# A change to a kernel

A Trainium2 kernel in raw Bass. Each change is traced through the code before it is run; then its result is given, and at the end why.

## The inputs

From the reference program:

~~~python
D_MODEL = 1024
BATCH = 1
SEQ = 1024
DEPTH = 1
DEC_BATCH = 8
DEC_SEQ = 8
PAST_LEN = 8192
PAGE_SIZE = 128
MIX_WIDTH = D_MODEL
WIDTH_A = MIX_WIDTH // 2
WIDTH_B = MIX_WIDTH - WIDTH_A
CHUNK = 128
HEADS_A = 8
HEAD_DIM_A = WIDTH_A // HEADS_A
POOL_WINDOWS = (2, 4, 8, 16)
POOL_GROUPS = len(POOL_WINDOWS)
POOL_GROUP_DIM = WIDTH_B // POOL_GROUPS
POOL_HIST = max(POOL_WINDOWS) - 1
PROJ_WIDTH = 2 * WIDTH_A + WIDTH_B
N_MEM = 256
X_HEADS = 4
X_HEAD_DIM = D_MODEL // X_HEADS
N_EXPERT_GROUPS = 4
EXPERTS_PER_GROUP = 4
N_EXPERTS = N_EXPERT_GROUPS * EXPERTS_PER_GROUP
TOP_K_INNER = 2
D_EXPERT = D_MODEL // 4
EPS = 1e-6
kernel_name = "hymba_gmlp_pool_hmoe_step"
~~~

The reference program's inputs, by name, type and shape:

~~~text
x_prompt: float32 [1, 1024, 1024]
x_sample: float32 [8, 8, 1024]
cache_mem_k: float32 [1, 8, 256, 4, 256]
cache_mem_v: float32 [1, 8, 256, 4, 256]
state_pool: float32 [1, 8, 15, 512]
mem_prompt: float32 [1, 256, 1024]
g_mix: float32 [1, 1024]
w_in: float32 [1, 1024, 1536]
g_v: float32 [1, 512]
w_s: float32 [1, 8, 128, 128]
b_s: float32 [1, 8, 128]
w_pool: float32 [1, 4, 128, 128]
s_pool: float32 [1, 512]
w_out: float32 [1, 1024, 1024]
g_mem: float32 [1024]
g_xattn: float32 [1, 1024]
w_xq: float32 [1, 1024, 1024]
w_xk: float32 [1, 1024, 1024]
w_xv: float32 [1, 1024, 1024]
w_xo: float32 [1, 1024, 1024]
g_ffn: float32 [1, 1024]
w_group: float32 [1, 1024, 4]
b_group: float32 [1, 4]
w_router: float32 [1, 1024, 16]
b_router: float32 [1, 16]
w_gate: float32 [1, 16, 1024, 256]
w_up: float32 [1, 16, 1024, 256]
w_down: float32 [1, 16, 256, 1024]
g_final: float32 [1024]
~~~

## The kernel

This version passes the check below. Parts that the changes do not touch are left out, as marked.

~~~python
from contextlib import ExitStack
import numpy as np
import concourse.bass as bass
from concourse import mybir
F32 = mybir.dt.float32
I32 = mybir.dt.int32
BF16 = mybir.dt.bfloat16
F32R = mybir.dt.float32r
ALU = mybir.AluOpType
ACT = mybir.ActivationFunctionType
AX_X = mybir.AxisListType.X
ds = bass.ds
P = 128
D = 1024
KC = D // P
SEQ = 1024
NB, NL = 8, 8
ROWS_S = NB * NL
NT = SEQ // P + 1
TS = NT - 1
WA = 512
HA, DHA = 8, 64
# ... lines 23 to 26 left out
MC = NM // P
# ... lines 28 to 39 left out
XG = 3
DONE = 3
XS = 6
NLP = P // 4
EARLY = EG
# ... lines 45 to 91 left out
def front_stage(nc, io, keep, base, x1_dram, kt_dram, vt_dram):
    sem = Sems(nc, keep["all"], "f")
    def at(n, s, kb, d=F32):
        return nc.alloc_sbuf_tensor_at("f_" + n, s, d, offset=base + int(kb * KB))
    ps, ident, nhalf, gcol = keep["ps"], keep["ident"], keep["nhalf"], keep["gcol"]
    SLAB = [P, KC, 512]
    win_raw = [at(f"win_raw{i}", SLAB, 32 * i) for i in range(3)]
    win_l = [at(f"win_l{i}", SLAB, 32 * i, F32R) for i in range(3)]
    win_h = [at(f"win_h{i}", SLAB, 32 * i + 16, F32R) for i in range(3)]
    rg_raw = [at(f"rg_raw{i}", SLAB, 96 + 32 * i) for i in range(2)]
    rg_l = [at(f"rg_l{i}", SLAB, 96 + 32 * i, F32R) for i in range(2)]
# ... lines 103 to 109 stand in the diff
    poolT = at("poolT", [P, WA], W + 36)
    wsT = at("wsT", [P, HA, P], W + 38)
# ... lines 112 to 121 stand in the diff
    kT = [at(f"kT{m}", [P, KC, P], W + 4 + 4 * m) for m in range(MC)]
    gmem, gmix = gcol[:, 0:KC], gcol[:, KC:2 * KC]
    rg_src = [io["w_xk"][0], io["w_xk"][1], io["w_xv"][0], io["w_xv"][1], io["w_out"][0], io["w_out"][1]]
    PLACE = [(rg_raw[0], rg_h[0], rg_l[0]), (rg_raw[1], rg_h[1], rg_l[1]), (win_raw[2], win_h[2], win_l[2]),
             (rg_raw[0], rg_h[0], rg_l[0]), (rg_raw[1], rg_h[1], rg_l[1]), (rg_raw[0], rg_h[0], rg_l[0])]
    c_ld, m_ld, wk0_ld, win_ld = sem("c_ld"), sem("m_ld", MC), sem("wk0_ld", 2), sem("win_ld", 3)
    rg_ld, x_ld, mix_ld, band_ld = sem("rg_ld", 2), sem("x_ld", 3), sem("mix_ld"), sem("band_ld")
    rhi_ok, rlo_ok, whi_ok, wlo_ok = (sem(n) for n in ("rhi_ok", "rlo_ok", "whi_ok", "wlo_ok"))
    const_ok, kv_ps, nat_ok, kT_ps, kT_ok = (sem(n) for n in ("const_ok", "kv_ps", "nat_ok", "kT_ps", "kT_ok"))
    k_st, v_st, kT_st, vT_ps, vT_ok = sem("k_st"), sem("v_st", 2), sem("kT_st"), sem("vT_ps"), sem("vT_ok")
    (sq_ok, r_ok, tr_ps, hTh_ok, hT_ok, v_ps, z_ps, u_ps, vg_ok, vsq_ok, vr_ok, v_ok, z_ok,
     u_ok, pool_ps, mix_ps, mixed_ok, poolT_ok, a_ok, y_ps, aT_ps, yh_ok, ah_ok, y_ok, aT_ok, out_ps, x1_ok) = (
        sem(n) for n in ("sq_ok", "r_ok", "tr_ps", "hTh_ok", "hT_ok", "v_ps", "z_ps",
                         "u_ps", "vg_ok", "vsq_ok", "vr_ok", "v_ok", "z_ok", "u_ok", "pool_ps", "mix_ps", "mixed_ok",
                         "poolT_ok", "a_ok", "y_ps", "aT_ps", "yh_ok", "ah_ok", "y_ok", "aT_ok", "out_ps", "x1_ok"))
    x1_st, cv_st, smp_st = sem("x1_st", 3), sem("cv_st"), sem("smp_st")
    WIN = (1, 2, 0)
    ORD = [TS] + list(range(TS))
# ... lines 140 to 149 stand in the diff
            for m in range(MC):
                sp.wait_ge(nat_ok, MC * h + m + 1)
                sp.dma_start(io["mem_k"][m * P:(m + 1) * P, h * 512:(h + 1) * 512], nat[m][h][:, :]).then_inc(k_st, 16)
        def store_v(h):
# ... lines 154 to 170 stand in the diff
                         (gv[:, :], io["g_v"].to_broadcast([P, WA])), (bias[:, :, :], io["bias"]),
                         (mixed[:, :], io["s_pool"].to_broadcast([P, WA])), (z[1][:, :], io["hist"])):
            sp.dma_start(dst, src).then_inc(mix_ld, 16)
        store_k(0)
        sp.wait_ge(kv_ps, 4)
        sp.dma_start(flat(rg_raw[1]), rg_src[4]).then_inc(rg_ld[1], 16)
        store_k(1)
        for m in range(MC):
            sp.wait_ge(kT_ok, m + 1)
            sp.dma_start(kt_dram[:, :, m * P:(m + 1) * P], kT[m][:, :, :]).then_inc(kT_st, 16)
        sp.wait_ge(kv_ps, 6)
        load_win(2)
        store_v(0)
# ... lines 184 to 203 stand in the diff
                sp.dma_start(band[:, :, :], io["band"][:, 1]).then_inc(band_ld, 16)
            if s >= TS:
                start_attention(sp, s - TS)
            sp.wait_ge(x1_ok, 2 * s)
# ... lines 208 to 213 stand in the diff
            sp.wait_ge(x1_st[b], 16 * len(range(b, NT, 3)))
        sp.wait_ge(k_st, 16 * (2 * MC + 1))
# ... lines 216 to 219 left out
    def pool_program(pool):
        pool.memset(ident[:, :], 0.0).then_inc(const_ok, 1)
        pool.memset(nhalf[:, :], -0.5).then_inc(const_ok, 1)
        pool.wait_ge(const_ok, 2)
        pool.affine_select(out=ident[:, :], in_=ident[:, :], compare_op=ALU.not_equal, fill=1.0, base=0,
                           pattern=[[-1, P]], channel_multiplier=1).then_inc(const_ok, 1)
        def rms(c, n, width, ok):
            pool.tensor_scalar(st[:, c + 1:c + 2], st[:, c:c + 1], 1.0 / width, EPS, ALU.mult, ALU.add).then_inc(ok, 1)
            pool.wait_ge(ok, 2 * n + 1)
            pool.tensor_tensor(st[:, c + 2:c + 3], st[:, c + 1:c + 2], nhalf[:, :], ALU.pow).then_inc(ok, 1)
        for m in range(MC):
            pool.wait_ge(sq_ok, m + 1)
            rms(4 * m, m, D, r_ok)
        def x_rms(s):
            pool.wait_ge(sq_ok, MC + s + 1)
            if s >= 2:
                pool.wait_ge(vg_ok, s - 1)
# ... lines 237 to 241 left out
        pool.affine_select(out=wsTs[:, :, :], in_=wsTs[:, :, :], compare_op=ALU.is_ge, fill=0.0, base=0,
                           pattern=[[0, HA], [1, ROWS_S]], channel_multiplier=-1).then_inc(const_ok, 1)
        pool.tensor_tensor(w_pool[:, :, :].rearrange("p g n -> p (g n)"), w_pool[:, :, :].rearrange("p g n -> p (g n)"),
                           mixed[:, :], ALU.mult).then_inc(const_ok, 1)
        pool.affine_select(out=wsT[:, :, :], in_=wsT[:, :, :], compare_op=ALU.is_ge, fill=0.0, base=0,
                           pattern=[[0, HA], [1, P]], channel_multiplier=-1).then_inc(const_ok, 1)
        for s in range(NT):
            if s + 1 < NT:
                x_rms(s + 1)
            pool.wait_ge(vsq_ok, s + 1)
            if s >= 1:
                pool.wait_ge(v_ok, s)
            rms(16, s, WA, vr_ok)
            if s == TS or s == 0:
# ... lines 256 to 259 left out
                if s:
                    pool.dma_start(io["pool_p"], z[s % 2][P - HIST:P, :]).then_inc(smp_st, 16)
# ... lines 262 to 274 stand in the diff
            act.wait_ge(win_ld[i], 32 if i == 2 else 16)
# ... lines 276 to 287 stand in the diff
            act.wait_ge(r_ok, 2 * m + 2)
            if n >= 4:
                act.wait_ge(kT_ps, m + 1)
                act.wait_ge(k_st, 16 * 2 * MC)
# ... lines 292 to 315 stand in the diff
        hi_slab(2)
        square(0)
        hi_win(0)
        natural(2, KVB[2])
# ... lines 320 to 330 stand in the diff
            if s == NT:
                start_attention(act)
            if s >= 1:
# ... lines 334 to 338 left out
                act.copy(poolT[:, :], ps[:, 6, :]).then_inc(poolT_ok, 1)
            if s < NT:
# ... lines 341 to 349 left out
                act.activation(v[:, :], ps[:, 3, :], ACT.Gelu_apprx_tanh, scale=xr(s)).then_inc(vg_ok, 1)
                act.wait_ge(vg_ok, s + 1)
# ... lines 352 to 358 stand in the diff
                act.wait_ge(y_ps, s)
                if s >= 2:
                    act.wait_ge(out_ps, 2 * (s - 1))
                act.copy(cTh[:, KC // 2:KC, :], turned(6)).then_inc(yh_ok, 1)
                act.wait_ge(aT_ps, s)
                act.copy(cTh[:, 0:KC // 2, :], turned(5)).then_inc(ah_ok, 1)
            if s < NT:
                act.wait_ge(u_ps, s + 1)
                if s == 0:
                    act.wait_ge(v_st[1], 16 * MC)
                act.activation(u[:, :], ps[:, 2, :], ACT.Gelu_apprx_tanh, scale=xr(s)).then_inc(u_ok, 1)
                if s + 1 < NT:
                    hi_hT(s + 1)
# ... lines 372 to 380 stand in the diff
        def lo_win(i):
            for c in range(KC):
                dve.wait_ge(whi_ok, KC * i + c + 1)
# ... lines 384 to 401 stand in the diff
        lo_win(0)
        lo_slab(3)
        for m in range(MC):
            dve.wait_ge(kT_ps, m + 1)
            dve.tensor_copy(kT[m][:, :, :], turned2).then_inc(kT_ok, 1)
# ... lines 407 to 413 left out
        lo_slab(4)
        lo_win(2)
        for s in range(NT + 1):
            if s == NT:
                start_attention(dve)
            if s >= 1:
                if s == 1:
                    dve.wait_ge(const_ok, 3 + 2)
# ... lines 422 to 428 left out
                dve.tensor_tensor(u[:, :], u[:, :], mixed[:, :], ALU.mult).then_inc(a_ok, 1)
# ... lines 430 to 434 left out
            if s >= 1:
                dve.wait_ge(yh_ok, s)
                dve.tensor_tensor(cTl[:, KC // 2:KC, :], turned(6), cTh[:, KC // 2:KC, :].bitcast(F32),
                                  ALU.subtract).then_inc(y_ok, 1)
                dve.wait_ge(ah_ok, s)
                dve.tensor_tensor(cTl[:, 0:KC // 2, :], turned(5), cTh[:, 0:KC // 2, :].bitcast(F32),
                                  ALU.subtract).then_inc(aT_ok, 1)
            if s < NT:
# ... lines 443 to 453 left out
                if s == 0:
                    lo_slab(5)
            if s >= 1:
                for h in range(2):
                    dve.wait_ge(out_ps, 2 * (s - 1) + h + 1)
# ... lines 459 to 478 stand in the diff
                    if n == 0:
                        pe.wait_ge(hT_ok, KC * m + c + 1)
                    pe.matmul(ps[:, bank, :], mTh[m][:, c, :], hi[:, c, :], start=(c == 0), stop=False)
# ... lines 482 to 500 stand in the diff
            if s == 0:
                pe.wait_ge(mix_ld, 16 * 9)
                pe.wait_ge(const_ok, 3 + 1)
            if s == 1:
                pe.wait_ge(band_ld, 32)
                pe.wait_ge(const_ok, 3 + 3)
# ... lines 507 to 520 left out
            rows, wt = (P, wsT) if s else (ROWS_S, wsTs)
# ... lines 522 to 525 left out
        def turn_mixed(s):
            pe.wait_ge(poolT_ok, s + 1)
            if s == 0:
                pe.wait_ge(const_ok, 3 + 2)
# ... lines 530 to 534 left out
            for c in range(WA // P):
                last = pe.transpose(ps[:, 5, c * P:(c + 1) * P], u[:, c * P:(c + 1) * P], ident[:, :])
            last.then_inc(aT_ps, 1)
        def out(s):
            pe.wait_ge(aT_ok, s + 1)
            for h in range(2):
# ... lines 541 to 544 left out
                hi, lo = PLACE[4 + h][1:]
                last = split_product(pe, ps[:, 7 if h == 0 else 5, :],
# ... lines 547 to 566 stand in the diff
                last = pe.transpose(ps[:, 6 - 2 * m + c // 4, c % 4 * P:(c % 4 + 1) * P],
                                    nat[m][c // 4][:, c % 4 * P:(c % 4 + 1) * P], ident[:, :])
            last.then_inc(vT_ps, 1)
        for s in range(NT + 1):
# ... lines 571 to 574 left out
            if s < NT:
                pe.wait_ge(hT_ok, 2 * KC + s + 1)
# ... lines 577 to 583 stand in the diff
            if s == NT:
                start_attention(pe, 1)
            if s < NT:
# ... lines 587 to 589 left out
                    pe.wait_ge(vT_ok, MC)
                project(s, 1, 4, z_ps)
# ... lines 592 to 599 stand in the diff
                         smp_st=smp_st, tr_ps=tr_ps, hTh_ok=hTh_ok, hT_ok=hT_ok, sq_ok=sq_ok, r_ok=r_ok, const_ok=const_ok, u_ok=u_ok, yh_ok=yh_ok, junk=junk)
    return sp_program, pool_program, act_program, dve_program, pe_program
def attention_stage(nc, io, keep, base, x1_dram, kt_dram, vt_dram):
# ... lines 603 to 605 left out
    def at(n, s, kb, d=F32):
        return nc.alloc_sbuf_tensor_at("t_" + n, s, d, offset=base + int(kb * KB))
    X, ps, ident, nhalf = (keep[n] for n in ("x", "ps", "ident", "nhalf"))
    gx = keep["gcol"][:, 2 * KC:3 * KC]
# ... lines 610 to 624 left out
    hTh, hTl = ([at(f"hT{n}{i}", [P, KC, P], (160, 12)[i] + (0 if n == "h" else 4), F32R) for i in range(2)] for n in "hl")
    E = at("E", [P, D], 170)
    pTh, pTl = at("pTh", [P, KC, P], 4, F32R), at("pTl", [P, KC, P], 8, F32R)
    junk = [at(f"junk{i}", [P, D], (170, 178)[i], BF16) for i in range(2)]
    st, sm, gxs = keep["ast"], keep["asm"], keep["gxs"]
    wq_ld, wqT_ld, xS_ld, kt_ld, vt_ld, wo_ld = (sem(n) for n in ("wq_ld", "wqT_ld", "xS_ld", "kt_ld", "vt_ld", "wo_ld"))
# ... lines 631 to 637 stand in the diff
         "hS_ok", "qS_ps", "qS_ok", "qT_ps", "qT_ok", "fold_ps", "fh_ok", "fl_ok", "ks_ps", "max_ok",
# ... lines 639 to 641 left out
    turned = lambda b: ps[:, b:b + 2, :].rearrange("p b (c t) -> p (b c) t", t=P)
# ... lines 643 to 650 left out
    def sp_early(sp, part):
        if part == 0:
# ... lines 653 to 655 left out
            sp.wait_ge(F["u_ps"], NT)
            sp.wait_ge(F["x1_st"][0], 16)
            for g in range(2):
                sp.dma_start(xS[g * ROWS_S:(g + 1) * ROWS_S, :], x1_dram[TS * P:TS * P + ROWS_S, :]).then_inc(xS_ld, 16)
# ... lines 660 to 677 left out
    def sp_program(sp):
        def load_x(t, which):
            sp.dma_start(X[:, t, :], x1_dram[t * P:(t + 1) * P, :]).then_inc(x_ld[which], 16)
# ... lines 681 to 696 left out
    def pool_program(pool):
# ... lines 698 to 701 left out
        for n in range(NT):
# ... lines 703 to 708 left out
            if n == 0:
                pool.wait_ge(r_ok, 2 * TH0 + 2)
                pool.wait_ge(F["out_ps"], 2 * NT)
                for g in range(2):
                    rows = slice(g * ROWS_S, (g + 1) * ROWS_S)
                    pool.wait_ge(zero_ok, 6 + 2 + g)
                    pool.tensor_copy(xS2[rows, :], xS[rows, g * 512:(g + 1) * 512]).then_inc(zero_ok, 1)
                pool.wait_ge(zero_ok, 6 + 4)
    def act_early(act):
        act.wait_ge(xS_ld, 32)
        act.wait_ge(sq_ok, TH0)
        act.activation(F["junk"][:, :], xS[:, :], ACT.Square, accum_out=st[:, 0:1]).then_inc(sq_ok, 1)
    def act_program(act, start_routing):
        def square(t):
            act.wait_ge(x_ld[0 if t < 3 else 1 if t < 7 else 2], (48, 64, 16)[0 if t < 3 else 1 if t < 7 else 2])
            act.wait_ge(sq_ok, TH0 + t + 1)
            act.activation(junk[t >= 2][:, :], X[:, t, :], ACT.Square, accum_out=st[:, 4 * t + 4:4 * t + 5]).then_inc(sq_ok, 1)
        def fold_hi(k):
            act.wait_ge(fold_ps, k + 1)
            if k < KC:
                if k == 0:
                    act.wait_ge(zero_ok, 6 + 1)
                act.activation(WKh[:, k, :], wide(fold_bank(k)), ACT.Identity, scale=gxs[:, k:k + 1]).then_inc(fh_ok, 1)
            else:
                if k == KC + 4:
                    act.wait_ge(zero_ok, 6 + 4)
                act.copy(VWh[k - KC][:, :], wide(fold_bank(k))).then_inc(fh_ok, 1)
        def exps(k, bank, out, scale):
            act.wait_ge(nb_ok, k + 1)
            c = XH * (k % 3)
            for h in range(XH):
                last = act.activation(out[:, h * NM:(h + 1) * NM], wide(bank)[:, h * NM:(h + 1) * NM], ACT.Exp,
                                      bias=sm[:, 1, c + h:c + h + 1], scale=scale,
                                      accum_out=sm[:, 2, c + h:c + h + 1])
            last.then_inc(exp_ok, 1)
        def sample_out(n):
# ... lines 745 to 751 stand in the diff
                act.wait_ge(sc_ps, 2 * (t - 1))
            act.copy(hTh[t % 2][:, :, :], turned(0)).then_inc(hTh_ok, 1)
        act.wait_ge(qS_ps, 1)
        act.wait_ge(r_ok, 2 * TH0 + 2)
        act.activation(qS[:, :], ps[:, 1, :], ACT.Identity, scale=st[:, 2:3]).then_inc(qS_ok, 1)
# ... lines 757 to 774 left out
        act.wait_ge(r_ok, 2 * TH0 + 4)
        exps(2, 2, E, st[:, 6:7])
        hi_hT(1)
        for t in range(TS + 1):
            if t >= 1:
# ... lines 780 to 782 left out
                act.copy(pTh[:, :, :], turned(4)).then_inc(pTh_ok, 1)
            if 1 <= t < TS:
                act.wait_ge(tp_ps, 2 + t)
                act.wait_ge(r_ok, 2 * TH0 + 2 * t + 4)
                exps(2 + t, 2, E, st[:, 4 * t + 6:4 * t + 7])
            if 1 <= t and t + 1 < TS:
                hi_hT(t + 1)
            if t + 2 < TS:
                square(t + 2)
# ... lines 792 to 798 stand in the diff
        def fold_lo(k):
            dve.wait_ge(fh_ok, k + 1)
            b = fold_bank(k)
            if k < KC:
                dve.scalar_tensor_tensor(out=WKl[:, k, :], in0=wide(b), scalar=gxs[:, k:k + 1],
                                         in1=WKh[:, k, :].bitcast(F32), op0=ALU.mult, op1=ALU.subtract).then_inc(fl_ok, 1)
            else:
                dve.tensor_tensor(VWl[k - KC][:, :], wide(b), VWh[k - KC][:, :].bitcast(F32), ALU.subtract).then_inc(
                    fl_ok, 1)
        def maxima(k, bank, scores):
            dve.wait_ge(*scores)
            c = XH * (k % 3)
            dve.tensor_reduce(sm[:, 0, c:c + XH], heads(bank), AX_X, ALU.max).then_inc(max_ok, 1)
# ... lines 812 to 814 left out
            else:
                t = k - 2
                dve.wait_ge(r_ok, 2 * TH0 + 2 * t + 4)
# ... lines 818 to 825 left out
        def turned_p(n):
# ... lines 827 to 829 left out
            dve.tensor_copy(pS[:, n, :, :], turned(2 + 2 * n)).then_inc(pS_ok, 1)
# ... lines 831 to 873 left out
        for g in range(2):
            rows, cols = slice(g * ROWS_S, (g + 1) * ROWS_S), slice(g * 512, (g + 1) * 512)
# ... lines 876 to 878 left out
        for t in range(TS + 1):
            if t >= 1:
                dve.wait_ge(pTh_ok, t)
                dve.tensor_tensor(pTl[:, :, :], turned(4), pTh[:, :, :].bitcast(F32), ALU.subtract).then_inc(pT_ok, 1)
# ... lines 883 to 888 left out
            if t == TS - 1:
                scaled(dve, 0)
                scaled(dve, 1)
            if t == TS:
                for n in range(2, XS):
                    scaled(dve, n)
            if t >= 1:
                for h in range(2):
                    if t == TS and h == 1:
                        scaled(dve, XS)
                        scaled(dve, XS + 1)
                    dve.wait_ge(out_ps, 2 * (t - 1) + h + 1)
                    x = X[:, t - 1, h * 512:(h + 1) * 512]
                    dve.tensor_tensor(x, x, ps[:, 6 + h, :], ALU.add).then_inc(x2_ok, 1)
# ... lines 903 to 909 stand in the diff
            last.then_inc(th_ps, 1)
# ... lines 911 to 918 left out
    def pe_program(pe, turn_scaled):
        def fold(k):
# ... lines 921 to 927 left out
            elif k == NF - 1:
                pe.wait_ge(hT_ok, HT0 + 1)
# ... lines 930 to 982 left out
        def turn(t):
            pe.wait_ge(x_ld[0 if t < 3 else 1 if t < 7 else 2], (48, 64, 16)[0 if t < 3 else 1 if t < 7 else 2])
            pe.wait_ge(hT_ok, HT0 + t) if t else pe.wait_ge(fl_ok, 14)
            for c in range(KC):
                last = pe.transpose(ps[:, c // 4, c % 4 * P:(c % 4 + 1) * P], X[:, t, c * P:(c + 1) * P], ident[:, :])
            last.then_inc(th_ps, 1)
# ... lines 989 to 1069 left out
    sb("before", [P, P])
# ... lines 1071 to 1083 left out
    at = n % RING * FC * D
    sp.dma_start(keep["raw"][p][:, at:at + FC * D], io["w_e"][n * P:(n + 1) * P, p * FC * D:(p + 1) * FC * D]).then_inc(
        keep["w_ld"][p], 16)
def routing_stage(nc, io, keep, base, h_dram, acc_dram):
    sem = Sems(nc, keep["all"], "r")
    X, ps, ident, nhalf, xs = (keep[n] for n in ("x", "ps", "ident", "nhalf", "xs"))
    WT, IDX, TAB, GATE = (keep[n] for n in ("wt", "idx", "tab", "gate"))
# ... lines 1091 to 1094 left out
    IDXR, IDXF = keep["idxr"], keep["idxf"]
    ORD = [TS] + list(range(TS))
    gffn, wr, bcol, stack, before, cst, tok, pad, c_ld = (
# ... lines 1098 to 1109 left out
    junk = sb("a", "junk", [P, D], BF16)
    st = sb("a", "st", [P, 4 * NT])
# ... lines 1112 to 1134 left out
    irow_b = sb("a", "irow_b", [P, P], BF16)
    nrow_b, second = sb("a", "nrow_b", [P, K2], BF16), sb("a", "second", [P, K2])
# ... lines 1137 to 1143 stand in the diff
    idx_ok, routed = keep["idx_ok"], keep["routed"]
    fall4 = cst[:, 0:4]
# ... lines 1146 to 1154 left out
    def sp_program(sp):
        def store(n):
            t = ORD[n]
# ... lines 1158 to 1161 left out
        sp.wait_ge(A_["sc_ps"], 2 * TS)
# ... lines 1163 to 1167 left out
        sp.wait_ge(A_["out_ps"], 2 * TS)
# ... lines 1169 to 1176 left out
        sp.dma_start(X[:, TS - 1, :], io["g_final"].to_broadcast([P, D])).then_inc(keep["front"]["c_ld"], 16)
    def pool_program(pool):
        pool.wait_ge(A_["sc_ps"], 2 * TS)
        pool.memset(ones_b[:, :], 1.0).then_inc(ones_ok, 1)
        for n in range(NT):
            pool.wait_ge(sq_ok, SQ0 + n + 1)
            pool.tensor_scalar(st[:, 4 * n + 1:4 * n + 2], st[:, 4 * n:4 * n + 1], 1.0 / D, EPS, ALU.mult,
                               ALU.add).then_inc(r_ok, 1)
            pool.wait_ge(r_ok, 2 * SQ0 + 2 * n + 1)
# ... lines 1186 to 1188 left out
    def square(act, n):
        act.wait_ge(sq_ok, SQ0 + n)
        act.wait_ge(A_["x2_ok"], 2 * n + 1)
        act.activation(junk[:, :], X[:, ORD[n], :], ACT.Square, accum_out=st[:, 4 * n:4 * n + 1]).then_inc(sq_ok, 1)
    def act_early(act):
        act.wait_ge(A_["sc_ps"], 2 * TS)
        for n in range(AHEAD):
            square(act, n)
    def act_program(act):
        def copy_logits(n):
            act.wait_ge(lg_ps, n + 1)
            act.activation(lgT[:, n, :], logit(n), ACT.Identity, bias=bcol[:, :]).then_inc(lgT_ok, 1)
        def store(n):
            act.wait_ge(xs_ok, n + 1)
            act.dma_start(h_dram[ORD[n] * P:(ORD[n] + 1) * P, :], xs[n % XS]).then_inc(h_st[n % XS][0], 16)
        act.wait_ge(c_ld, 16 * keep["routing_loads"])
        for n in range(3):
# ... lines 1206 to 1212 stand in the diff
            if n == 0:
                for q in range(3, XS):
                    store(q)
                square(act, XS + 1)
                act.copy(before_b[:, :], before[:, :]).then_inc(bf_ok, 1)
                act.copy(irow_b[:, :], irow).then_inc(bf_ok, 1)
            if n == 1:
                store(XS)
                square(act, XS + 2)
            if n == 2:
                store(XS + 1)
            if n == NT - 1:
                store(XS + 2)
# ... lines 1226 to 1231 left out
        act.wait_ge(A_["out_ps"], 2 * TS)
        for q, stored in h_st[XS - 2:]:
            act.wait_ge(q, stored + 16)
        for p in range(2):
            act.wait_ge(keep["w_ld"][p], 16)
            act.copy(keep["Wh"][p][:, 0:FC * D], keep["raw"][p][:, 0:FC * D]).then_inc(keep["hi_ok"][p], 1)
# ... lines 1238 to 1240 left out
        act.activation(An[:, 1, :, :], A[:, :, :], ACT.Identity, scale=p1).then_inc(pA_ok, 1)
# ... lines 1242 to 1244 left out
    def turn(pe, n):
        pe.wait_ge(xs_ok, n + 1)
        if n >= 2:
            pe.wait_ge(hT_ok, HT0 + n - 1)
        for c in range(KC):
            last = pe.transpose(ps[:, BT(n).start + c // 4, c % 4 * P:(c % 4 + 1) * P], xs[n % XS][:, c * P:(c + 1) * P],
                                ident[:, :])
        last.then_inc(tr_ps, 1)
# ... lines 1253 to 1296 left out
    def scaled(dve, n):
        dve.wait_ge(r_ok, 2 * SQ0 + 2 * n + 2)
        if n == 0:
            dve.wait_ge(c_ld, 16 * keep["routing_loads"])
# ... lines 1301 to 1307 stand in the diff
    count = [0]
    def then_of(dve):
# ... lines 1310 to 1314 left out
    def dve_program(dve):
# ... lines 1316 to 1332 left out
        v(d4[:, :, :], GL, bcast(m["gmax"][:, :], 4), ALU.subtract).then_inc(d_ok, 1)
# ... lines 1334 to 1435 left out
        last = pe.matmul(out, xl, wh, start=False, stop=(n == len(pairs) - 1))
    return last
def experts_stage(nc, io, keep, h_dram, acc_dram):
# ... lines 1439 to 1441 left out
    def at(n, s, kb, d=F32):
        return nc.alloc_sbuf_tensor_at("e_" + n, s, d, offset=keep["base"] + int(kb * KB))
    ps, ident, IDX, IDXR, IDXF, TAB, GATE, X, st = (
# ... lines 1445 to 1450 left out
    nhalf = keep["nhalf"]
    done, gf = X[:, 4:4 + DONE, :], X[:, TS - 1, :]
    junk = at("junk", [P, D], 172, BF16)
    x_ld, a_ld, y_st, acc_st = sem("x_ld", XG), sem("a_ld"), sem("y_st"), keep["acc_st"]
    g_ld, G0 = keep["front"]["c_ld"], 16
    f_ok, f_st, end_st = sem("f_ok"), sem("f_st"), keep["end_st"]
    sq_ok, r_ok = (keep["front"][n] for n in ("sq_ok", "r_ok"))
    SQ0 = MC + 3 * NT - EARLY
    hi_ok, lo_ok, idx_ok, routed = keep["hi_ok"], sem("lo_ok", 3), keep["idx_ok"], keep["routed"]
    tr_ps, xTh_ok, xT_ok, gu_ps, sg_ok, a_ok, aT_ps, aTh_ok, aT_ok, dn_ps, y_ok = (
        sem(n) for n in ("tr_ps", "xTh_ok", "xT_ok", "gu_ps", "sg_ok", "a_ok", "aT_ps", "aTh_ok", "aT_ok", "dn_ps",
                         "y_ok"))
    turned = ps[:, 0:2, :].rearrange("p b (c t) -> p (b c) t", t=P)
# ... lines 1464 to 1662 left out
    def pe_program(pe, gates):
        def turn(j, like):
            pe.wait_ge(x_ld[j % XG], 16 * (j // XG) + 16)
            if like >= 1:
                pe.wait_ge(xT_ok, j)
            for c in range(KC):
                last = pe.transpose(ps[:, c // 4, c % 4 * P:(c % 4 + 1) * P], xg[:, j % XG, c * P:(c + 1) * P],
                                    ident[:, :])
            last.then_inc(tr_ps, 1)
# ... lines 1672 to 1720 left out
def build(nc, io):
# ... lines 1722 to 1726 left out
    with ExitStack() as ctx:
        sb = lambda c, n, s, d=F32: c.enter_context(nc.sbuf_tensor(n, s, d))
        keep = {"all": ctx}
        keep["ps"] = ctx.enter_context(nc.psum_tensor("ps", [P, 8, 512], F32))
        keep["ident"] = sb(ctx, "ident", [P, P])
        keep["nhalf"] = sb(ctx, "nhalf", [P, 1])
        keep["gcol"] = sb(ctx, "gcol", [P, 4 * KC + NG])
# ... lines 1734 to 1791 left out
def kernel(**inputs):
    import concourse.bacc as bacc
    from concourse.bass_utils import run_bass_kernel_spmd
    np_in = {k: np.asarray(v) for k, v in inputs.items()}
    nc = bacc.Bacc("TRN2", target_bir_lowering=False, num_devices=1, dynamic_dma_scratch_size=4096)
    arrays, io = {}, {}
    def give(name, a):
        a = np.ascontiguousarray(a)
        arrays["in_" + name] = a
        io[name] = nc.dram_tensor("in_" + name, a.shape, mybir.dt.from_np(a.dtype), kind="ExternalInput").ap()
    def chunks(w):
        return w.reshape(w.shape[0] // P, P, w.shape[1]).transpose(1, 0, 2)
    def slabs(w):
        return np.stack([chunks(w[:, n:n + 512]).reshape(P, -1) for n in range(0, w.shape[1], 512)])
    f = np.float32
# ... lines 1807 to 1814 stand in the diff
    for n in ("w_xq", "w_xo"):
        give(n, chunks(np_in[n][0]))
    give("w_xqT", chunks(np_in["w_xq"][0].T))
    for n in ("w_xk", "w_xv", "w_in", "w_out"):
        give(n, slabs(np_in[n][0]))
    give("g_mem", np_in["g_mem"].reshape(1, D))
    give("s_pool", np_in["s_pool"].reshape(1, WA))
    w_s = np_in["w_s"][0]
    give("wsT", w_s.transpose(2, 0, 1))
    wsTs = np.zeros((ROWS_S, HA, ROWS_S), f)
    for b in range(NB):
        wsTs[b * NL:(b + 1) * NL, :, b * NL:(b + 1) * NL] = w_s[:, 0:NL, 0:NL].transpose(2, 0, 1)
    give("wsTs", wsTs)
    band, bandp = banded()
    give("band", band.transpose(1, 0, 2, 3))
# ... lines 1830 to 1852 left out
    give("stack", np.tile(np.eye(NLP, dtype=f)[:, 0:NL2], (P // NLP, 1)))
    give("before", np.triu(np.ones((P, P), f), 1))
    at = np.arange(NE) % RING * FC * D
# ... lines 1856 to 1871 left out
    for n, s in outs:
        io[n] = nc.dram_tensor("out_" + n, s, F32, kind="ExternalOutput").ap().rearrange(views[n])
# ... lines 1874 to 1877 left out
~~~

## The check

Each version is built for the chip and then run in the instruction-level simulator with its race detector on. The run must end, and the outputs must be finite and agree with the reference within bounds. A version can fail by a data race, a semaphore race, a deadlock, NaN or inf, wrong values, a read of memory that it has not written, or a refusal by the build. The simulator fills memory that was never written with NaN and refuses most reads of bytes that still belong to an earlier tile.

## Change 1, to the kernel above

~~~diff
--- before.py
+++ after.py
@@ -103,7 +103,8 @@
     rg_h = [at(f"rg_h{i}", SLAB, 96 + 32 * i + 16, F32R) for i in range(2)]
     W = 160
     xin = at("xin", [P, 3, D], W)
-    hTh, hTl = at("hTh", [P, KC, P], W + 12, F32R), at("hTl", [P, KC, P], W + 16, F32R)
+    hTh = at("hTh", [P, KC, P], W + 12, F32R)
+    xT, hTl = ([at(f"{n}{i}", [P, KC, P], W + (16, 52)[i], d) for i in range(2)] for n, d in (("xT", F32), ("hTl", F32R)))
     cTh, cTl = at("cTh", [P, KC, P], W + 20, F32R), at("cTl", [P, KC, P], W + 24, F32R)
     z = [at(f"z{i}", [P, WA], W + 28 + 2 * i) for i in range(2)]
     u, v = at("u", [P, WA], W + 32), at("v", [P, WA], W + 34)
@@ -112,10 +113,12 @@
     wsTs = at("wsTs", [ROWS_S, HA, ROWS_S], W + 42)
     band, bandp = at("band", [P, NG, P], W + 44), at("bandp", [P, NG, P], W + 46)
     w_pool, gv = at("w_pool", [P, NG, P], W + 48), at("gv", [P, WA], W + 50)
-    junk, junkv = at("junk", [P, D], W + 52, BF16), at("junkv", [P, WA], W + 54, BF16)
-    mixed = at("mixed", [P, WA], W + 55)
-    bias = at("bias", [P, 2, HA], W + 57)
-    st = at("st", [P, 24], W + 57.25)
+    junk = at("junk", [P, D], W + 52, BF16)
+    mixed = at("mixed", [P, WA], W + 56)
+    bias = at("bias", [P, 2, HA], W + 58)
+    st = at("st", [P, 24], W + 58.25)
+    squares, squares_v = ps[:, 0:2, :].rearrange("p b n -> p (b n)"), ps[:, 3, :]
+    memT = [at(f"memT{m}", [P, KC, P], W + (24, 42)[m]) for m in range(MC)]
     mTh = [cTh, at("mTh", [P, KC, P], W + 38, F32R)]
     mTl = [cTl, at("mTl", [P, KC, P], W + 42, F32R)]
     nat = [[z[0], u], [v, poolT]]
@@ -140,10 +143,13 @@
     flat = lambda t: t[:, :, :].rearrange("p c n -> p (c n)")
     turned = lambda b: ps[:, b, :].rearrange("p (c t) -> p c t", t=P)
     turned2 = ps[:, 0:2, :].rearrange("p b (c t) -> p (b c) t", t=P)
+    x_in = lambda s: 32 * (s // 3 + 1) + (16 if s % 3 else 0)
     xr = lambda s: st[:, 10 + 4 * (s % 2):11 + 4 * (s % 2)]
     def sp_program(sp, start_attention):
         def load_x(s):
             sp.dma_start(xin[:, s % 3, :], io["x"][ORD[s] * P:(ORD[s] + 1) * P, :]).then_inc(x_ld[s % 3], 16)
+        def load_xT(s):
+            sp.dma_start(flat(xT[s % 2]), io["xT"][ORD[s]]).then_inc(x_ld[s % 3], 16)
         def load_win(i):
             sp.dma_start(flat(win_raw[i]), io["w_in"][WIN[i]]).then_inc(win_ld[i], 16)
         def store_k(h):
@@ -154,17 +160,21 @@
             for m in range(MC):
                 sp.wait_ge(nat_ok, 4 + MC * h + m + 1)
                 sp.dma_start(io["mem_v"][m * P:(m + 1) * P, h * 512:(h + 1) * 512], nat[m][h][:, :]).then_inc(v_st[h], 16)
+        sp.dma_start(flat(memT[0]), io["memT"][0]).then_inc(m_ld[0], 16)
+        sp.dma_start(gcol[:, :], io["gcol"]).then_inc(c_ld, 16)
+        for c, n, ld in ((0, 2, wk0_ld[0]), (2, 2, wk0_ld[1]), (4, 4, rg_ld[0])):
+            sp.dma_start(rg_raw[0][:, c:c + n, :].rearrange("p c n -> p (c n)"),
+                         rg_src[0][:, c * 512:(c + n) * 512]).then_inc(ld, 16)
+        sp.dma_start(flat(memT[1]), io["memT"][1]).then_inc(m_ld[1], 16)
         for m in range(MC):
-            sp.dma_start(xin[:, 1 + m, :], io["mem"][m * P:(m + 1) * P, :]).then_inc(m_ld[m], 16)
-        sp.dma_start(gcol[:, :], io["gcol"]).then_inc(c_ld, 16)
-        for q in range(2):
-            sp.dma_start(rg_raw[0][:, 4 * q:4 * q + 4, :].rearrange("p c n -> p (c n)"),
-                         rg_src[0][:, q * 2048:(q + 1) * 2048]).then_inc(wk0_ld[q], 16)
+            sp.dma_start(xin[:, 1 + m, :], io["mem"][m * P:(m + 1) * P, :]).then_inc(x_ld[1 + m], 16)
         sp.dma_start(flat(rg_raw[1]), rg_src[1]).then_inc(rg_ld[1], 16)
         sp.dma_start(flat(win_raw[2]), rg_src[2]).then_inc(win_ld[2], 16)
+        load_xT(0)
+        load_win(0)
         load_x(0)
-        load_win(0)
         load_win(1)
+        load_xT(1)
         sp.wait_ge(kv_ps, 2)
         sp.dma_start(flat(rg_raw[0]), rg_src[3]).then_inc(rg_ld[0], 16)
         for dst, src in ((bandp[:, :, :], io["bandp"][:, 1]), (w_pool[:, :, :], io["w_pool"]),
@@ -184,20 +194,22 @@
         sp.wait_ge(kv_ps, 8)
         for dst, src in ((wsTs[:, :, :], io["wsTs"]), (band[:, :, :], io["band"][:, 2]), (wsT[:, :, :], io["wsT"])):
             sp.dma_start(dst, src).then_inc(mix_ld, 16)
-        sp.dma_start(flat(rg_raw[0]), rg_src[5]).then_inc(rg_ld[0], 16)
-        store_v(1)
         for m in range(MC):
             sp.wait_ge(vT_ok, m + 1)
             sp.dma_start(vt_dram[:, :, m * P:(m + 1) * P], kT[m][:, :, :]).then_inc(kT_st, 16)
+        store_v(1)
         sp.wait_ge(kT_st, 16 * 2 * MC)
-        for s in (1, 2):
-            load_x(s)
+        load_x(1)
+        sp.dma_start(flat(rg_raw[0]), rg_src[5]).then_inc(rg_ld[0], 16)
+        load_x(2)
         sp.dma_start(io["pool_s"][:, 0:HIST - NL, :], io["state"][:, NL:HIST, :]).then_inc(k_st, 16)
         for s in range(1, NT + 1):
             if s == 1:
                 sp.wait_ge(pool_ps, 1)
                 sp.dma_start(band[:, :, :], io["band"][:, 0]).then_inc(band_ld, 16)
                 sp.dma_start(bandp[:, :, :], io["bandp"][:, 0]).then_inc(band_ld, 16)
+                sp.wait_ge(u_ps, 1)
+                load_xT(2)
             if s == 2:
                 sp.wait_ge(pool_ps, 2)
                 sp.wait_ge(band_ld, 32)
@@ -208,6 +220,8 @@
             sp.dma_start(x1_dram[ORD[s - 1] * P:(ORD[s - 1] + 1) * P, :], xin[:, (s - 1) % 3, :]).then_inc(
                 x1_st[(s - 1) % 3], 16)
             if s + 2 < NT:
+                sp.wait_ge(u_ps, s + 1)
+                load_xT(s + 2)
                 sp.wait_ge(x1_st[(s - 1) % 3], 16 * ((s - 1) // 3 + 1))
                 load_x(s + 2)
         for b in range(3):
@@ -262,13 +276,13 @@
                 else:
                     pool.dma_start(io["pool_s"][:, HIST - NL:HIST, :], z[0][0:ROWS_S, :]).then_inc(smp_st, 16)
     def act_program(act, start_attention):
-        def hi_slab(n):
+        def hi_slab(n, quarters=range(4)):
             raw, hi, _ = PLACE[n]
-            for q in range(4):
+            for q in quarters:
                 if n == 0:
-                    act.wait_ge(wk0_ld[q // 2], 16)
+                    act.wait_ge((wk0_ld[0], wk0_ld[1], rg_ld[0], rg_ld[0])[q], 16)
                 elif q == 0:
-                    act.wait_ge(win_ld[2] if n == 2 else rg_ld[n in (1, 4)], 16 if n < 4 else 32)
+                    act.wait_ge(win_ld[2] if n == 2 else rg_ld[n in (1, 4)], (0, 16, 16, 32, 32, 48)[n])
                 act.copy(hi[:, 2 * q:2 * q + 2, :], raw[:, 2 * q:2 * q + 2, :]).then_inc(rhi_ok, 1)
         def hi_win(i):
             act.wait_ge(c_ld, 16)
@@ -276,12 +290,11 @@
             for c in range(KC):
                 act.activation(win_h[i][:, c, :], win_raw[i][:, c, :], ACT.Identity, scale=gmix[:, c:c + 1]).then_inc(
                     whi_ok, 1)
-        def hi_mem(m):
+        def hi_mem(m, chunks=range(KC)):
             act.wait_ge(c_ld, 16)
-            act.wait_ge(tr_ps, m + 1)
-            for c in range(KC):
-                act.activation(mTh[m][:, c, :], ps[:, 6 * m + c // 4, c % 4 * P:(c % 4 + 1) * P], ACT.Identity,
-                               scale=gmem[:, c:c + 1]).then_inc(hTh_ok, 1)
+            act.wait_ge(m_ld[m], 16)
+            for c in chunks:
+                act.activation(mTh[m][:, c, :], memT[m][:, c, :], ACT.Identity, scale=gmem[:, c:c + 1]).then_inc(hTh_ok, 1)
         def natural(n, bank):
             h, m = n // MC % 2, n % MC
             act.wait_ge(kv_ps, n + 1)
@@ -292,24 +305,31 @@
             act.activation(nat[m][h][:, :], ps[:, bank, :], ACT.Identity, scale=st[:, 4 * m + 2:4 * m + 3]).then_inc(
                 nat_ok, 1)
         def square(s):
-            act.wait_ge(x_ld[s % 3], 16 * (s // 3 + 1))
+            act.wait_ge(x_ld[s % 3], x_in(s))
             act.wait_ge(sq_ok, MC + s)
+            if s == 1:
+                act.wait_ge(kT_ok, MC)
             if s >= 2:
                 act.wait_ge(r_ok, 2 * (MC + s) - 2)
-            act.activation(junk[:, :], xin[:, s % 3, :], ACT.Square,
+            act.activation(squares, xin[:, s % 3, :], ACT.Square,
                            accum_out=st[:, 8 + 4 * (s % 2):9 + 4 * (s % 2)]).then_inc(sq_ok, 1)
         def hi_hT(s):
-            act.wait_ge(tr_ps, MC + s + 1)
+            act.wait_ge(x_ld[s % 3], x_in(s))
             if s:
                 act.wait_ge(u_ps, s)
-            act.copy(hTh[:, :, :], turned2).then_inc(hTh_ok, 1)
-        hi_mem(0)
-        hi_slab(0)
+            act.copy(hTh[:, :, :], xT[s % 2][:, :, :]).then_inc(hTh_ok, 1)
+        act.wait_ge(const_ok, 2)
+        act.activation(st[:, 20:21], nhalf[:, :], ACT.Identity)
+        hi_mem(0, range(4))
+        hi_slab(0, (0, 1))
+        hi_mem(0, range(4, KC))
+        hi_slab(0, (2, 3))
         hi_mem(1)
         for m in range(MC):
+            act.wait_ge(x_ld[1 + m], 16)
             if m:
                 act.wait_ge(sq_ok, m)
-            act.activation(junk[:, :], xin[:, 1 + m, :], ACT.Square, accum_out=st[:, 4 * m:4 * m + 1]).then_inc(sq_ok, 1)
+            act.activation(squares, xin[:, 1 + m, :], ACT.Square, accum_out=st[:, 4 * m:4 * m + 1]).then_inc(sq_ok, 1)
         hi_slab(1)
         natural(0, KVB[0])
         natural(1, KVB[1])
@@ -320,11 +340,11 @@
         natural(3, KVB[3])
         hi_slab(3)
         hi_win(1)
+        hi_hT(0)
         natural(4, KVB[4])
         natural(5, KVB[5])
         natural(6, KVB[6])
         natural(7, KVB[7])
-        hi_hT(0)
         hi_slab(4)
         hi_win(2)
         for s in range(NT + 1):
@@ -352,7 +372,7 @@
                 if s >= 1:
                     act.wait_ge(vsq_ok, s)
                     act.wait_ge(vr_ok, 2 * s)
-                act.activation(junkv[:, :], v[:, :], ACT.Square, accum_out=st[:, 16:17]).then_inc(vsq_ok, 1)
+                act.activation(squares_v, v[:, :], ACT.Square, accum_out=st[:, 16:17]).then_inc(vsq_ok, 1)
                 if s + 1 < NT:
                     square(s + 1)
             if s >= 1:
@@ -372,9 +392,9 @@
                 if s == 0:
                     hi_slab(5)
     def dve_program(dve, start_attention):
-        def lo_slab(n):
+        def lo_slab(n, quarters=range(4)):
             raw, hi, lo = PLACE[n]
-            for q in range(4):
+            for q in quarters:
                 dve.wait_ge(rhi_ok, 4 * n + q + 1)
                 dve.tensor_tensor(lo[:, 2 * q:2 * q + 2, :], raw[:, 2 * q:2 * q + 2, :],
                                   hi[:, 2 * q:2 * q + 2, :].bitcast(F32), ALU.subtract).then_inc(rlo_ok, 1)
@@ -384,18 +404,21 @@
                 dve.scalar_tensor_tensor(out=win_l[i][:, c, :], in0=win_raw[i][:, c, :], scalar=gmix[:, c:c + 1],
                                          in1=win_h[i][:, c, :].bitcast(F32), op0=ALU.mult,
                                          op1=ALU.subtract).then_inc(wlo_ok, 1)
-        def lo_mem(m):
-            for c in range(KC):
-                dve.wait_ge(hTh_ok, KC * m + c // 4 * 4 + 4)
-                dve.scalar_tensor_tensor(out=mTl[m][:, c, :], in0=ps[:, 6 * m + c // 4, c % 4 * P:(c % 4 + 1) * P],
+        def lo_mem(m, chunks=range(KC)):
+            for c in chunks:
+                dve.wait_ge(hTh_ok, KC * m + c + 1)
+                dve.scalar_tensor_tensor(out=mTl[m][:, c, :], in0=memT[m][:, c, :],
                                          scalar=gmem[:, c:c + 1], in1=mTh[m][:, c, :].bitcast(F32), op0=ALU.mult,
                                          op1=ALU.subtract).then_inc(hT_ok, 1)
         def lo_hT(s):
             dve.wait_ge(hTh_ok, 2 * KC + s + 1)
-            dve.tensor_tensor(hTl[:, :, :], turned2, hTh[:, :, :].bitcast(F32), ALU.subtract).then_inc(hT_ok, 1)
+            dve.tensor_tensor(hTl[s % 2][:, :, :], xT[s % 2][:, :, :], hTh[:, :, :].bitcast(F32),
+                              ALU.subtract).then_inc(hT_ok, 1)
         dve.wait_ge(c_ld, 16)
-        lo_mem(0)
-        lo_slab(0)
+        lo_mem(0, range(4))
+        lo_slab(0, (0, 1))
+        lo_mem(0, range(4, KC))
+        lo_slab(0, (2, 3))
         lo_mem(1)
         lo_slab(1)
         lo_slab(2)
@@ -459,20 +482,12 @@
                     half = xin[:, (s - 1) % 3, h * 512:(h + 1) * 512]
                     dve.tensor_tensor(half, half, ps[:, 7 if h == 0 else 5, :], ALU.add).then_inc(x1_ok, 1)
     def pe_program(pe, start_attention):
-        def turn_mem(m):
-            pe.wait_ge(m_ld[m], 16)
-            for c in range(KC):
-                last = pe.transpose(ps[:, 6 * m + c // 4, c % 4 * P:(c % 4 + 1) * P], xin[:, 1 + m, c * P:(c + 1) * P],
-                                    ident[:, :])
-            last.then_inc(tr_ps, 1)
         def slab(n):
             _, hi, lo = PLACE[n]
             for m in range(MC):
                 bank = KVB[2 * n + m]
                 if n == 3:
                     pe.wait_ge(nat_ok, 2)
-                if n == 2:
-                    pe.wait_ge(hT_ok, 2 * KC)
                 for c in range(KC):
                     if m == 0:
                         pe.wait_ge(rlo_ok, 4 * n + c // 2 + 1)
@@ -482,19 +497,12 @@
                     pe.matmul(ps[:, bank, :], mTl[m][:, c, :], hi[:, c, :], start=False, stop=False)
                     last = pe.matmul(ps[:, bank, :], mTh[m][:, c, :], lo[:, c, :], start=False, stop=(c == KC - 1))
                 last.then_inc(kv_ps, 1)
-        def turn(s):
-            pe.wait_ge(x_ld[s % 3], 16 * (s // 3 + 1))
-            pe.wait_ge(hT_ok, 2 * KC + s) if s else pe.wait_ge(kT_ok, MC)
-            for c in range(KC):
-                last = pe.transpose(ps[:, c // 4, c % 4 * P:(c % 4 + 1) * P], xin[:, s % 3, c * P:(c + 1) * P],
-                                    ident[:, :])
-            last.then_inc(tr_ps, 1)
         def project(s, i, bank, done):
             for c in range(KC):
                 if s == 0:
                     pe.wait_ge(wlo_ok, KC * i + c + 1)
                 pe.matmul(ps[:, bank, :], hTh[:, c, :], win_h[i][:, c, :], start=(c == 0), stop=False)
-                pe.matmul(ps[:, bank, :], hTl[:, c, :], win_h[i][:, c, :], start=False, stop=False)
+                pe.matmul(ps[:, bank, :], hTl[s % 2][:, c, :], win_h[i][:, c, :], start=False, stop=False)
                 last = pe.matmul(ps[:, bank, :], hTh[:, c, :], win_l[i][:, c, :], start=False, stop=(c == KC - 1))
             last.then_inc(done, 1)
         def mix(s):
@@ -547,20 +555,19 @@
                                      [((cTh[:, c, :], cTl[:, c, :]), (hi[:, c, :], lo[:, c, :])) for c in range(KC)])
                 last.then_inc(out_ps, 1)
         pe.wait_ge(const_ok, 3)
-        turn_mem(0)
-        turn_mem(1)
         slab(0)
         slab(1)
         slab(2)
         pe.wait_ge(nat_ok, 4)
+        pe.wait_ge(sq_ok, MC + 1)
         for m in range(MC):
-            pe.wait_ge(kT_ok, m) if m else pe.wait_ge(hT_ok, KC)
+            if m:
+                pe.wait_ge(kT_ok, m)
             for c in range(KC):
                 last = pe.transpose(ps[:, c // 4, c % 4 * P:(c % 4 + 1) * P],
                                     nat[m][c // 4][:, c % 4 * P:(c % 4 + 1) * P], ident[:, :])
             last.then_inc(kT_ps, 1)
         slab(3)
-        turn(0)
         for m in range(MC):
             pe.wait_ge(nat_ok, 7 + m)
             for c in range(KC):
@@ -577,7 +584,7 @@
                 if s == 0:
                     pe.wait_ge(nat_ok, 8)
                 else:
-                    pe.wait_ge(vg_ok, s)
+                    pe.wait_ge(vsq_ok, s)
                 project(s, 0, 3, v_ps)
             if s >= 1:
                 turn_mixed(s - 1)
@@ -592,8 +599,6 @@
                 if s >= 1:
                     pe.wait_ge(u_ok, s)
                 project(s, 2, 2, u_ps)
-            if s + 1 < NT:
-                turn(s + 1)
             if s >= 1:
                 out(s - 1)
     keep["front"] = dict(c_ld=c_ld, v_ps=v_ps, z_ps=z_ps, u_ps=u_ps, y_ps=y_ps, aT_ps=aT_ps, out_ps=out_ps, x1_ok=x1_ok, x1_st=x1_st, kT_st=kT_st, cv_st=cv_st,
@@ -631,7 +636,7 @@
     kv_ld, x_ld = sem("kv_ld", 4), sem("x_ld", 3)
     keep["attention_ld"] = [(q, 16 * 4) for q in kv_ld] + [(x_ld[0], 16 * 3), (x_ld[1], 16 * 4)]
     th_ps, hTh_ok, hT_ok, sq_ok, r_ok, zero_ok = (F[n] for n in ("tr_ps", "hTh_ok", "hT_ok", "sq_ok", "r_ok", "const_ok"))
-    TH0, HT0 = MC + NT, 2 * KC + NT
+    TH0, HT0, TR0 = MC + NT, 2 * KC + NT, 0
     (hS_ok, qS_ps, qS_ok, qT_ps, qT_ok, fold_ps, fh_ok, fl_ok, ks_ps, max_ok, nb_ok, exp_ok, inv_ok,
      p_ok, tp_ps, pS_ok, pv_ps, oS_ok, oT_ps, oT_ok, outS_ps, sc_ps, pTh_ok, pT_ok, out_ps,
      x2_ok) = (sem(n) for n in (
@@ -745,7 +750,7 @@
             act.wait_ge(pv_ps, 2)
             act.copy(oS[:, n, :], wide(2 + 2 * n)).then_inc(oS_ok, 1)
         def hi_hT(t):
-            act.wait_ge(th_ps, TH0 + t + 2)
+            act.wait_ge(th_ps, TR0 + t + 2)
             if t == 0:
                 act.wait_ge(tp_ps, 2)
             elif t >= 2:
@@ -792,7 +797,7 @@
             if t == TS - 1:
                 start_routing(act)
     def dve_early(dve):
-        dve.wait_ge(th_ps, TH0 + 1)
+        dve.wait_ge(th_ps, TR0 + 1)
         dve.tensor_tensor(hS[:, :, :], ps[:, 0, :].rearrange("p (c r) -> p c r", r=ROWS_S), bcast(gx, ROWS_S),
                           ALU.mult).then_inc(hS_ok, 1)
     def dve_program(dve, scaled):
@@ -903,7 +908,7 @@
     def pe_early(pe, part):
         if part == 0:
             pe.wait_ge(xS_ld, 32)
-            pe.wait_ge(hT_ok, HT0)
+            pe.wait_ge(sq_ok, TH0)
             for c in range(KC):
                 last = pe.transpose(ps[:, 0, c * ROWS_S:(c + 1) * ROWS_S], xS[0:ROWS_S, c * P:(c + 1) * P],
                                     ident[0:ROWS_S, 0:ROWS_S])
@@ -1137,7 +1142,7 @@
     sec = sb("c", "sec", [P, NTILE])
     ones_ok, h_st = sem("ones_ok"), keep["h_st"]
     sq_ok, r_ok, tr_ps, hT_ok = (keep["front"][n] for n in ("sq_ok", "r_ok", "tr_ps", "hT_ok"))
-    SQ0, HT0 = MC + 2 * NT, 2 * KC + NT + TS
+    SQ0, HT0, TR0 = MC + 2 * NT, 2 * KC + NT + TS, NT
     (xs_ok, lg_ps, lgT_ok, lgt_ps, bf_ok, step_ok, d_ok, e_ok, M_ok, cnt_ps, A_ok, pA_ok, nA_ok, big_ok, idx_ps, G_ok,
      gate_ps) = (sem(n) for n in ("xs_ok", "lg_ps", "lgT_ok", "lgt_ps", "bf_ok", "step_ok", "d_ok", "e_ok", "M_ok", "cnt_ps",
                                   "A_ok", "pA_ok", "nA_ok", "big_ok", "idx_ps", "G_ok", "gate_ps"))
@@ -1206,7 +1211,7 @@
             store(n)
         square(act, XS)
         for n in range(NT):
-            act.wait_ge(tr_ps, SQ0 + n + 1)
+            act.wait_ge(tr_ps, TR0 + n + 1)
             if n >= 2:
                 act.wait_ge(lg_ps, n - 1)
             act.copy(hT[n % 2][:, :, :], ps[:, BT(n), :].rearrange("p b (c t) -> p (b c) t", t=P)).then_inc(hT_ok, 1)
@@ -1301,7 +1306,7 @@
         if n == 2:
             dve.wait_ge(A_["tp_ps"], 2 + TS)
         if n >= XS:
-            dve.wait_ge(tr_ps, SQ0 + n - XS + 1)
+            dve.wait_ge(tr_ps, TR0 + n - XS + 1)
             dve.wait_ge(h_st[n % XS][0], h_st[n % XS][1] + 16)
         dve.scalar_tensor_tensor(out=xs[n % XS], in0=X[:, ORD[n], :], scalar=st[:, 4 * n + 2:4 * n + 3],
                                  in1=gffn[:, :], op0=ALU.mult, op1=ALU.mult).then_inc(xs_ok, 1)
@@ -1807,8 +1812,11 @@
     x = np.zeros((NT * P, D), f)
     x[0:SEQ] = np_in["x_prompt"][0]
     x[SEQ:SEQ + ROWS_S] = np_in["x_sample"].reshape(ROWS_S, D)
+    turned = lambda rows: rows.reshape(-1, P, KC, P).transpose(0, 3, 2, 1).reshape(-1, P, D)
     give("x", x)
+    give("xT", turned(x))
     give("mem", np_in["mem_prompt"][0])
+    give("memT", turned(np_in["mem_prompt"][0]))
     gcol = np.concatenate([np_in[n].reshape(KC, P).T for n in ("g_mem", "g_mix", "g_xattn", "g_ffn")]
                           + [np_in["s_pool"].reshape(NG, P).T], axis=1)
     give("gcol", gcol)
~~~

### Trace

1. Hunks in order.
   - Layout: `xT[i]` and `hTl[i]` share W+16 and W+52. `mixed`, `bias` and `st` move up 1 KiB. `squares` is PSUM banks 0-1, `squares_v` is bank 3, and `memT` sits at W+24 and W+42.
   - `x_in` is the new threshold on `x_ld`; `load_xT` is new.
   - SP start: `memT` on `m_ld`, w_xk[0] in three pieces, `mem` on `x_ld[1+m]`, then `load_xT(0)` and `load_xT(1)`.
   - SP later: `store_v(1)` and the `rg_src[5]` load move; `load_xT(2)` and `load_xT(s + 2)` wait on `u_ps`.
   - ACT: slab and memory halves, `squares`, `hi_hT` from `xT`, a warm-up into `st[:,20:21]`.
   - DVE: `lo_mem` per chunk, `lo_hT` in place.
   - PE: `turn_mem` and `turn` removed, `hTl[s % 2]`, new waits on `sq_ok` and `vsq_ok`.
   - Attention and routing: `TR0` replaces offsets on `tr_ps`. Host: `xT` and `memT`.

2. Layout. Each [P, 8, 128] fp32 tile is 4 KiB. `xT[1]`/`hTl[1]` cover W+52 to W+56 and `mixed` starts at W+56, so these do not overlap. `junk` (2 KiB at W+52) now lies on `hTl[1]`; its printed use is `F["junk"]` in `act_early`, behind `xS_ld` 32. Those loads follow `sp.wait_ge(F["u_ps"], NT)`, so the last projection has finished. `st` ends 1 KiB higher than before; `base` is left out, so the space total cannot be formed.

3. In-place memory path. `memT[0]` has the bytes of `cTl`, which is `mTl[0]`; `memT[1]` has the bytes of `mTl[1]`. `hi_mem` reads chunk c and raises `hTh_ok`; `lo_mem` waits `KC * m + c + 1`, then rewrites the same chunk element by element. Counts run 1..8 for m=0 and 9..16 for m=1. `hi_hT(0)` makes 17, which matches `2 * KC + s + 1` in `lo_hT(0)`. Band and `wsTs` reuse W+42 only after `kv_ps` 8.

4. Slab 0 loads. Pieces cover chunks 0-1, 2-3 and 4-7 on `wk0_ld[0]`, `wk0_ld[1]` and `rg_ld[0]`. `hi_slab(0)` uses the same order for q=0..3. The next `rg_ld[0]` increment follows `sp.wait_ge(kv_ps, 2)`, after that slab was consumed. Thresholds 32 for n=3 and 48 for n=5 fit the three loads; `rg_ld[1]` takes 16 and 32.

5. `x_ld` count by hand. Bank 0: `load_xT(0)` and `load_x(0)` give 32, and `x_in(0)` = 32, the full total. Bank 1: `mem` block 0 gives 16, `load_xT(1)` 16, `load_x(1)` 16, total 48 = `x_in(1)`. Bank 2: `mem` block 1, then `load_xT(2)`, `load_x(2)`, again 48. For s=3, `x_in` = 64 = four loads. The totals agree.

6. Can an intermediate value of `x_ld[1]` be met by the wrong load? ACT does `act.wait_ge(x_ld[1 + m], 16)`, with m=0 waiting for 16 on `x_ld[1]`, then squares `xin[:, 1, :]`. SP issues `sp.dma_start(xin[:, 1 + m, :], ...).then_inc(x_ld[1 + m], 16)`, then two weight loads, `load_xT(0)`, `load_win(0)`, `load_x(0)`, `load_win(1)`, `load_xT(1)`. The first SP wait, `sp.wait_ge(kv_ps, 2)`, comes after `load_xT(1)`. So the `mem` load and `load_xT(1)`, both raising `x_ld[1]`, may be in flight together with nothing between them.

7. Does queue order save it? The Trainium skill's DMA page says completion is not FIFO per issuing engine, and that when two in-flight DMAs share a semaphore, early engine completions of the later one can fill the count of the earlier. Sixteen can therefore be eight from each, or all from `xT`, while part of `mem` is still missing. ACT is no help: its wait has no link that holds `load_xT(1)` back. The finding holds: the wait at 16 on `x_ld[1]` is ambiguous. The unordered read of `xin[:, 1, :]` is its consequence.

8. Is bank 2 equal? `load_xT(2)` follows `sp.wait_ge(u_ps, 1)`. The first projection comes after `natural` results, which need `r_ok` and hence the `mem` squares. So the 16 on `x_ld[2]` is past before any further increment. Later trips: `load_xT(s + 2)` waits `u_ps` s+1; row s-1, the previous user of that semaphore, was already waited for in full by `hi_hT` and `square`. Only `x_ld[1]` at 16 is open.

9. PSUM. The memory squares and `square(0)` write banks 0-1. The K transposes into those banks now follow `pe.wait_ge(sq_ok, MC + 1)`, so ACT has finished. `square(1)` waits `kT_ok` MC, after DVE has read both. `KVB` is left out, so slab banks are not asserted. `squares_v` uses bank 3; project(s) waits `vsq_ok` s before rewriting it. In attention, bank 0 is first written after `sq_ok` TH0 = MC + NT, all front squares.

10. Removed `turn`. Its waits were `x_ld`, `hT_ok` and `kT_ok`; `hi_hT` now takes `x_ld` and `u_ps`. `load_xT(3)` overwrites `xT[1]`, also `hTl[1]`, after `u_ps` 2, when project(1) is done. The front raises `tr_ps` no more; attention raises it 1 + 8 = 9 = NT, agreeing with `TR0` 0 and then NT.

11. Warm-up and host. `const_ok` 2 covers both memsets before `nhalf` is read; printed front code uses no `st` column 20. `turned` maps row and column to [column, chunk, row], which is the layout of the removed transposes.

12. SP progress. At s=1, `u_ps` 1 needs only row 0; at s=7, the last trip with a further load is s=6 (s+2=8), waiting `u_ps` 7, which PE raises before `out(6)` and without row 8. No cycle shows.

13. Weighing: the deciding fault is step 6, present on every schedule as a missing order and met early, at the first memory square. It is expected to be reported as a semaphore race on `x_ld[1]`, ahead of any numeric effect. The residual doubt is how the checker treats two loads from one issuing queue.

Verdict before the run: it fails with a semaphore race (chance of passing: 20 in 100).

### Result

The version failed with a semaphore race.

~~~text
SemaphoreRace: Activation (I-2645) waits for semaphore $126 f_x_ld1 >= 16, which can be met by SP (I-240) (incremented it to 16) and also by SP (I-248) (incremented it to 32): on hardware the wait may pass after either.
~~~

## Trying a fix

Step 6 found it: I-2645 is the wait for 16 on x_ld[1]; likely I-240 is the mem load and I-248 load_xT(1). The latter must issue after that wait. kv_ps 2 needs no square; kv_ps 4 needs hi_slab(1), which follows both squares.

~~~diff
--- before.py
+++ after.py
@@ -175,5 +175,4 @@
         load_x(0)
         load_win(1)
-        load_xT(1)
         sp.wait_ge(kv_ps, 2)
         sp.dma_start(flat(rg_raw[0]), rg_src[3]).then_inc(rg_ld[0], 16)
@@ -185,4 +184,5 @@
         sp.wait_ge(kv_ps, 4)
         sp.dma_start(flat(rg_raw[1]), rg_src[4]).then_inc(rg_ld[1], 16)
+        load_xT(1)
         store_k(1)
         for m in range(MC):
~~~

At kv_ps 4, ACT has passed its wait for 16 on x_ld[1], so the load's increment is ordered after that wait. Totals stay 16, 32, 48, and the first consumer of xT[1] waits for 48. No wait on the way to kv_ps 4 needs xT[1], so no cycle arises. The residual risk is a second fault hidden by the first, for instance in the PSUM bank reuse, which rests on the left-out KVB, or in other left-out lines. Chance of passing: 77 in 100.

The patched version passed the check.

The pass confirms that, with `load_xT(1)` issued behind `sp.wait_ge(kv_ps, 4)`, the race on `x_ld[1]` is gone and the feared second fault does not show; the patched version was not run on a chip. It cures the fault with real order, somewhat later than needed: the wait at 16 would do, `kv_ps` 4 also awaits slab 1. It gives up the early start of that load. The try's "must issue after that wait" is too strict: an increment ordered after the one that the wait counted is safe too, for example `load_xT(1)` behind a wait on SP for 16 on `x_ld[1]`.

## Why change 1 failed

An increment that a wait did not count is safe when it is ordered after that wait, or after the increments that the wait counted; here it was ordered after neither. In the earlier kernel `mem` had its own `m_ld[m]`, and `x_ld[1]` carried only `load_x` transfers. The Trainium skill's DMA page reports stale reads of this kind on trn2, so a chip could square partly loaded rows of `mem`; not run here.

The trace in hindsight. Steps 6 and 7 decided it. Step 7 has one false detail: "or all from `xT`". Both loads span 128 partitions, so each uses 16 engines of the same SP queue; on each engine the strongly ordered increment of `xT` comes after that of `mem`. At a count of 16 at most eight can be from `xT`; "eight from each" stands and suffices. Steps 5 and 8 also take `load_xT(2)` for the next increment of `x_ld[2]` after `mem`, but SP issues `load_x(2)` first, before `sp.wait_ge(u_ps, 1)`. That load follows `sp.wait_ge(kT_st, 16 * 2 * MC)`, which the memory squares precede, so step 8's conclusion stands. The result settles step 13's doubt for this wait: the increments of these two loads from one issuing queue are not taken as ordered. Steps 2 and 9 left `base` and `KVB` open, as those lines are left out; the patched version shows that neither fails the check.

To carry over. When a load is moved onto a semaphore that later loads also raise, check, for every wait below the full total, that the next load is issued only after that wait is passed or after the loads that it counts have completed; issue order on the SP queue does not give that.
